# A change to a kernel

A Trainium2 kernel in Tile. Each change is traced through the code before it is run; then its result is given, and at the end why.

## The inputs

From the reference program:

~~~python
D_MODEL = 2048
BATCH = 1
SEQ = 512
DEPTH = 1
N_META = 16
CHUNK = 64
BLOCK = 128
PAD = BLOCK - N_META
CONV_W = 4
EPS = 1e-6
NEG = -1e30
DN_HEADS = 6
DN_DK = 128
DN_DV = 128
GLA_HEADS = 5
GLA_DK = 64
GLA_DV = 128
GLA_RANK = 16
GLA_NORMALIZER = 16.0
FOX_HEADS = 5
FOX_D = 128
DN_W = DN_HEADS * DN_DV
DN_KW = DN_HEADS * DN_DK
GLA_KW = GLA_HEADS * GLA_DK
GLA_W = GLA_HEADS * GLA_DV
FOX_W = FOX_HEADS * FOX_D
MIX_W = DN_W + GLA_W + FOX_W
DN_CONV_CH = 2 * DN_KW + DN_W
COL_SIZES = (DN_KW, DN_KW, DN_W, DN_W, DN_HEADS, DN_HEADS,
             GLA_KW, GLA_KW, GLA_W, GLA_W, GLA_RANK,
             FOX_W, FOX_W, FOX_W, FOX_W, FOX_HEADS)
IN_COLS = sum(COL_SIZES)
kernel_name = 'hymba_style_deltanet_gla_fox_hybrid'
_drawn_inputs = setup_inputs
def setup_inputs(seed: int = 0) -> dict:
    key = jax.random.key(seed)
    ks = jax.random.split(key, 16)
    f32 = jnp.float32
    x = jax.random.normal(ks[0], (BATCH, SEQ, D_MODEL), f32)
    meta_tokens = jax.random.normal(ks[1], (N_META, D_MODEL), f32)
    norm_w = 1.0 + 0.02 * jax.random.normal(ks[2], (DEPTH, D_MODEL), f32)
    w_in = jax.random.normal(ks[3], (DEPTH, D_MODEL, IN_COLS), f32) * D_MODEL ** -0.5
    conv_w = jax.random.normal(ks[4], (DEPTH, CONV_W, DN_CONV_CH), f32) * CONV_W ** -0.5
    a_log = jnp.log(jax.random.uniform(ks[5], (DEPTH, DN_HEADS), f32, 1.0, 16.0))
    dt = jnp.exp(jax.random.uniform(ks[6], (DEPTH, DN_HEADS), f32, math.log(1e-3), math.log(1e-1)))
    dt_bias = dt + jnp.log(-jnp.expm1(-dt))
    dn_norm_w = 1.0 + 0.02 * jax.random.normal(ks[7], (DEPTH, DN_DV), f32)
    w_gk2 = jax.random.normal(ks[8], (DEPTH, GLA_RANK, GLA_KW), f32) * GLA_RANK ** -0.5
    b_gk = 0.1 * jax.random.normal(ks[9], (DEPTH, GLA_KW), f32)
    gla_norm_w = 1.0 + 0.02 * jax.random.normal(ks[10], (DEPTH, GLA_DV), f32)
    b_f = 2.0 + 0.5 * jax.random.normal(ks[11], (DEPTH, FOX_HEADS), f32)
    w_out = jax.random.normal(ks[12], (DEPTH, MIX_W, D_MODEL), f32) * (MIX_W ** -0.5) * (2 * DEPTH) ** -0.5
    final_norm_w = 1.0 + 0.02 * jax.random.normal(ks[13], (D_MODEL,), f32)
    return {'x': x, 'meta_tokens': meta_tokens, 'norm_w': norm_w, 'w_in': w_in, 'conv_w': conv_w,
            'a_log': a_log, 'dt_bias': dt_bias, 'dn_norm_w': dn_norm_w, 'w_gk2': w_gk2,
            'b_gk': b_gk, 'gla_norm_w': gla_norm_w, 'b_f': b_f, 'w_out': w_out,
            'final_norm_w': final_norm_w}
def setup_inputs(seed=0):
    import zlib
    import numpy as np
    out = dict(_drawn_inputs(seed))
    spreads = {}
    factors = {'norm_w': 4.449,
     'a_log': 4.117,
     'dn_norm_w': 8.0,
     'b_gk': 5.891,
     'gla_norm_w': 8.0,
     'b_f': 4.113,
     'final_norm_w': 2.774}
    for name, (base, spread) in spreads.items():
        noise = np.random.default_rng([zlib.crc32(name.encode()), seed]).standard_normal(out[name].shape)
        drawn = base * np.exp(spread * noise) if base else spread * noise
        out[name] = jnp.asarray(drawn.astype(out[name].dtype))
    for name, factor in factors.items():
        out[name] = (out[name] * factor).astype(out[name].dtype)
    return out
~~~

## The kernel

This version passes the check below. Parts that the changes do not touch are left out, as marked.

~~~python
from contextlib import ExitStack
import concourse.bass as bass
import concourse.tile as tile
from concourse import mybir
from concourse._compat import with_exitstack
from concourse.masks import make_identity
F32 = mybir.dt.float32
F32R = mybir.dt.float32r
I32 = mybir.dt.int32
U8 = mybir.dt.uint8
BF16 = mybir.dt.bfloat16
AF = mybir.ActivationFunctionType
# ... lines 13 to 15 left out
P = 128
D = 2048
KT = D // P
NM = 16
S = 512
T = NM + S
# ... lines 22 to 27 left out
LOW = -87.0
DN_HEADS, GLA_HEADS, FOX_HEADS = 6, 5, 5
SH = 8
NK = 8
# ... lines 32 to 65 left out
GATE_COLS, COLS, BLOCK_OF = _cols()
NBLK = len(COLS) // P
@with_exitstack
def tile_hybrid_trunk(ctx, tc, xT, xtok, mtok, w_gate, w_in, w_out, w_dn, consts, lmask, fin_w, out, dbg=None):
# ... lines 70 to 75 left out
    wp = pool("wp", 2)
    six = pool("six", 14)
# ... lines 78 to 81 left out
    def row(name, dt=F32):
        return wk.tile([P, 3 + T], dt, tag="row", bufs=7, name=name)
    def t15(name, shape=(P, H, P), dt=F32):
        return wk.tile(list(shape), dt, tag="t15", bufs=6, name=name)
    V, A, G, PE = nc.vector, nc.scalar, nc.gpsimd, nc.tensor
# ... lines 87 to 90 left out
    ident = cst.tile([P, P], F32, name="ident")
    make_identity(nc, ident)
    ones = t15("ones", (P, P))
    G.memset(ones, 1.0)
    eps_c = cst.tile([P, 1], F32, name="eps_c")
    G.memset(eps_c, EPS)
    half_c = cst.tile([P, 2], F32, name="half_c")
    G.memset(half_c, 0.0)
    for e in range(2):
        G.memset(half_c[64 * e : 64 * e + 64, e : e + 1], 1.0)
    zero_c = cst.tile([P, 1], F32, name="zero_c")
    G.memset(zero_c, 0.0)
# ... lines 103 to 107 left out
    G.memset(gsc, 1.0)
    G.memset(gsc[:, 0:1], 0.0)
    G.memset(gsc[:, NM:].rearrange("p (b t) -> p b t", b=NB)[:, :, 0:1], 0.0)
# ... lines 111 to 119 left out
    def load_half(src, name, raw=None):
        if raw is None:
            raw = wp.tile([P, 1024], F32, tag="raw", name=f"raw{name}")
        nc.sync.dma_start(out=raw, in_=src)
        hi = wp.tile([P, 1024], F32R, tag="hi", name=f"whi{name}")
        lo = wp.tile([P, 1024], F32R, tag="lo", name=f"wlo{name}")
        split(raw, hi, lo)
        due[0] += rate[0]
        while due[0] > 0 and chores:
            cost = next(chores[0], None)
            if cost is None:
                chores.pop(0)
# ... lines 132 to 135 left out
    def split(raw, hi, lo):
        with tc.high_priority(offset=1000000):
            pace[0] = A.copy(hi, raw).ins
            pace[1] = V.tensor_tensor(out=lo, in0=raw, in1=hi.bitcast(F32), op=ALU.subtract).ins
            splits.append(pace[1])
            heads_.append(pace[0])
    pace, splits, heads_, waits = [None, None], [], [], []
    def paced(*ins):
        for x in ins:
            tc.add_manual_dep(x.ins, pace[x.ins.engine == pace[1].engine].name, mybir.DependencyInfo(
                mybir.DependencyClass.NoSync, mybir.DependencyReason.DATA), reason="paced")
    def load_rows(src, name):
        n = src.shape[-1]
        raw = row(f"raw{name}")[:, :n]
        nc.sync.dma_start(out=raw, in_=src)
        both = six.tile([P, 2, 512], F32R, tag="six", name=f"w{name}")
        hi, lo = both[:, 0, :n], both[:, 1, :n]
        split(raw, hi, lo)
        return hi, lo
    def part(name, n=512):
        return hp.tile([P, T], F32R, tag="x", name=name)[:, :n]
    order, later, sooner = [], [], []
    PLACE = {
        "pss00": (('gv', 3), 66),
        "pss01": (('gv', 3), 72),
        "pss02": (('gv', 3), 88),
        "pss03": (('gk', 2), 2),
        "pss04": (('gk', 2), 12),
# ... lines 164 to 181 stand in the diff
    head = {}
    def place(tile, mm):
        if tile in PLACE:
            key, n = PLACE.pop(tile)
            later.append((mm.ins, (key, n)))
    xh, xl = [], []
    rstd = cst.tile([P, T], F32, name="rstd")
    def inproj_part(ps, parts, k0, n, hi, lo, m=P):
        for j in range(n):
            k = k0 + j
            for wt, xx in ((hi, xh), (hi, xl), (lo, xh)):
                for p_, (t0, nt) in zip(ps, parts):
                    mm = PE.matmul(p_[:, :nt], wt[:, j * m : (j + 1) * m], xx[k][:, t0 : t0 + nt],
                                   start=(k == 0 and wt is hi and xx is xh),
                                   stop=(k == KT - 1 and wt is lo))
                    order.append(mm.ins)
    def inproj_begin(key, meta=True, first=0):
        b = BLOCK_OF[key]
        n = (T - first) // 2
        parts = [(first, n), (first + n, n)] if meta else [(NM, S)]
        ps = [psb.tile([P, 512], F32, tag="b", name=f"pp{b}_{i}") for i in range(len(parts))]
        return b, ps, parts
    done = {}
    def inproj(key, meta=True, first=0):
        if key not in done:
            b, ps, parts = inproj_begin(key, meta, first)
            head[key] = len(order)
            for half in range(2):
                inproj_part(ps, parts, 8 * half, 8, *load_half(w_in[b, half], f"{b}_{half}"))
            done[key] = [(p_[:, :n], t0, n) for p_, (t0, n) in zip(ps, parts)]
        return done.pop(key)
    NF = 4
    def first_quarter(i, q):
        return load_rows(w_in[BLOCK_OF["dz", i], q // 2][:, (q % 2) * 512 : (q % 2 + 1) * 512], f"{i}q{q}")
    def load_x(c):
        t = six.tile([P, 2, T], F32, tag="six", name=f"xs{c}")
        for j in range(2):
            k = 2 * c + j
            if c == 0:
                nc.sync.dma_start(out=t[:, j], in_=xT[:, k])
                if j == 0:
                    wq.append(first_quarter(0, 0))
            elif j == 0:
                nc.sync.dma_start(out=t, in_=xT[:, k : k + 2, :])
            xh.append(part(f"xh{k}", T))
            xl.append(part(f"xl{k}", T))
            A.activation(xh[k], t[:, j], AF.Copy, scale=nwc[:, k : k + 1])
            V.scalar_tensor_tensor(out=xl[k], in0=t[:, j], scalar=nwc[:, k : k + 1],
                                   in1=xh[k].bitcast(F32), op0=ALU.mult, op1=ALU.subtract)
    pw = psm.tile([P, 512], F32, tag="m", name="warm")
    for i in range(10):
        PE.matmul(pw[:, :P], ones, ones, start=True, stop=True)
    def first_part(ps, q, hi, lo, j):
        k = 4 * q + j
        for wt, xx in ((hi, xh), (hi, xl), (lo, xh)):
            mm = PE.matmul(ps[:, :S], wt[:, j * P : (j + 1) * P], xx[k][:, NM:T],
                      start=(k == 0 and wt is hi and xx is xh), stop=(k == KT - 1 and wt is lo))
        return mm
    begun = [inproj_begin(("dz", h), False)[1:] for h in range(NF)]
    for q in range(4):
        wq = []
        load_x(2 * q)
        for i in range(NF):
            if q + i > 0:
                wq.append(first_quarter(i, q))
            if i == 1:
                load_x(2 * q + 1)
        for j in range(4):
            for i in range(NF):
                mm = first_part(begun[i][0][0], q, *wq[i], j)
                if q + j + i == 0:
                    with tc.issue_after(mm.ins):
                        for _ in range(5):
                            PE.matmul(pw[:, :P], ones, ones, start=True, stop=True)
        if q == 1:
            more_constants()
    for h in range(NF):
        done["dz", h] = [(p_[:, :n], t0, n) for p_, (t0, n) in zip(*begun[h])]
    ssq = wk.tile([P, 5, 2], F32, tag="ssq", bufs=1, name="ssq")
    rsc = wk.tile([P, 5], F32, tag="rsc", bufs=1, name="rsc")
    G.memset(ssq, 1.0)
    for b in range(5):
        r = NM if b == 4 else P
        for c in range(2):
            t = wp.tile([P, 1024], F32, tag=("raw", "hi", "lo")[(2 * b + c) % 3], name=f"xt{b}{c}")
            src = mtok if b == 4 else xtok[b * P : (b + 1) * P]
            nc.sync.dma_start(out=t[:r], in_=src[:, c * 1024 : (c + 1) * 1024])
# ... lines 269 to 272 left out
    pr = [psm.tile([P, 512], F32, tag="m", name=f"pr{a}") for a in range(2)]
    for b in range(5):
        r = NM if b == 4 else P
        dg = t15(f"dg{b}", (P, P))
        V.tensor_scalar_mul(dg[:r, :r], ident[:r, :r], rsc[:r, b : b + 1])
        o = pr[1][:, :NM] if b == 4 else pr[0][:, b * P : (b + 1) * P]
        PE.matmul(o, ones[:r], dg[:r, :r], start=True, stop=True)
    A.copy(rstd[:, NM:], pr[0])
    A.copy(rstd[:, :NM], pr[1][:, :NM])
    wgr = wp.tile([P, 1024], F32, tag="raw", name="rawgate")
    nc.sync.dma_start(out=wgr, in_=w_gate)
    wg = []
    for i, tag in enumerate(("hi", "lo")):
# ... lines 286 to 289 left out
        wg.append(w3)
    def evac(parts, dst, off=0, rows=slice(0, P), scale=None):
        for p_, t0, n in parts:
            o = dst[rows, off + t0 : off + t0 + n]
            if scale is None:
                V.tensor_tensor(out=o, in0=p_[rows], in1=rstd[rows, t0 : t0 + n], op=ALU.mult)
            else:
                V.scalar_tensor_tensor(out=o, in0=p_[rows], scalar=scale, in1=rstd[rows, t0 : t0 + n],
                                       op0=ALU.mult, op1=ALU.mult)
    def silu(dst, src, name):
        n = src.shape[-1]
        t = row(f"st{name}")[:, :T]
        t = t[:, :n]
        G.tensor_scalar_max(t, src, LOW)
        A.activation(t, t, AF.Exp, scale=-1.0)
        A.activation(t, t, AF.Ln, bias=1.0)
        A.activation(t, t, AF.Exp, scale=-1.0)
        V.tensor_tensor(out=dst, in0=src, in1=t, op=ALU.mult)
    zs, triples = {}, {}
    def z_slot(kind, h):
        if (kind, h // 3) not in triples:
            triples[kind, h // 3] = six.tile([P, 3, T], F32, tag="six", name=f"zs{kind}{h // 3}")
        return triples[kind, h // 3][:, h % 3, :S]
    def gate_z(kind, h, t=None):
        parts = inproj((kind, h), meta=False)
        p_, t0, n = parts[0]
        z = row(f"z{kind}{h}")[:, :T]
        V.tensor_tensor(out=z[:, :S], in0=p_, in1=rstd[:, t0 : t0 + n], op=ALU.mult)
        if t is None:
            t = z_slot(kind, h) if kind == "dz" else z[:, :S]
        silu(t, z[:, :S], f"{kind}{h}")
        zs[kind, h] = t
        if kind == "gz":
            if h >= G1:
                r = row(f"zg{h}")[:, :S]
# ... lines 325 to 329 left out
    for h in range(NF):
        gate_z("dz", h)
    misc = row("misc")[:64, :T]
# ... lines 333 to 344 left out
    gcn = six.tile([48, T + 320], F32R, tag="six", name="gcn")
    glr, wgk = gcn[:, :T], gcn[:, T:]
    raw = row("rawgk")[:48, :320]
    nc.sync.dma_start(out=raw, in_=consts[:48, 101:421])
    whi = row("wghi", dt=F32R)[:48, :320]
    A.copy(whi, raw)
    V.tensor_scalar_mul(raw, raw, mcc[:48, 6:7])
    V.scalar_tensor_tensor(out=wgk, in0=whi.bitcast(F32), scalar=mcc[:48, 7:8], in1=raw, op0=ALU.mult, op1=ALU.add)
# ... lines 353 to 355 left out
    gw = six.tile([P, 3, T], F32, tag="six", name="gw")
# ... lines 357 to 359 left out
    def gates():
# ... lines 361 to 372 left out
        for b in range(NB):
            PE.transpose(pt[:, b * 17 : b * 17 + 17], ga[gr, NM + b * P : NM + (b + 1) * P], ident[gr, gr])
        PE.transpose(pt[:NM, 4 * 17 : 5 * 17], ga[gr, 0:NM], ident[gr, gr])
        V.tensor_copy(gcol[:, 0:4, :], pt[:, : 4 * 17].rearrange("p (b r) -> p b r", b=4))
        V.tensor_copy(gcol[:NM, 4, :], pt[:NM, 4 * 17 : 5 * 17])
    gates()
    dump("gcol", gcol[:, 0:4])
    KC = NK * P
    PAIRS = [(h, *b) for h in range(H1, FOX_HEADS) for b in (("fk", "fq"), ("fv", "fz"))][SKIP:]
    ti = drp.tile([len(PAIRS), 4, P, KC], F32, name="ti")
    tw = drp.tile([SH // 2, 4, P, 1024], F32, name="tw")
    zd = drp.tile([DN_HEADS + GLA_HEADS + FOX_HEADS - 1, P, S], F32, name="zd")
    def steps_of(jobs):
        for kind, out_, in_ in jobs:
            if kind:
                paced(G.dma_start(out=out_, in_=in_, accum_op=ALU.add, max_dma_last_dim=2048))
            else:
                paced(G.dma_start(out=out_, in_=in_))
            yield 1.6 if kind else 1
    def in_jobs(n):
        h, one, two = PAIRS[n]
        w = lambda key, half: w_in[BLOCK_OF[key, h], half][:, :KC]
        o = [ti[n, i] for i in range(4)]
        return [[(0, o[0], w(two, 0)), (0, o[2], w(one, 0)), (0, o[1], w(one, 0)), (0, o[3], w(one, 1))],
                [(1, o[0], w(two, 1)), (1, o[2], w(two, 0))], [(1, o[1], o[0])], [(1, o[3], o[1])]]
# ... lines 398 to 402 left out
    def jobs(*groups):
        for st in range(4):
            for g_ in groups:
                chores.append(steps_of(g_[st]))
    xt_ = {}
    def x_sums(ks):
        three = {}
        for k in ks:
            three[k] = six.tile([P, 3, T], F32R, tag="six", name=f"t_{k}")
            V.memset(three[k][:, 0, 0:1].bitcast(F32), 0.0)
        for k in ks:
            o3 = three[k]
            r1, r2 = row(f"xa{k}")[:, :T], row(f"xb{k}")[:, :T]
            nc.gpsimd.dma_start(out=r1, in_=xT[:, k])
            nc.gpsimd.dma_start(out=r2, in_=xT[:, k + 8])
# ... lines 418 to 426 left out
    def x_last():
        for k in range(NK):
            r = row(f"xe{k}")[:, :T]
            nc.gpsimd.dma_start(out=r.rearrange("p (i t) -> p i t", i=2), in_=xT[:, k : k + 9 : 8, HT:])
# ... lines 431 to 434 left out
            tc.add_manual_dep(x.ins, kqs[-1].name, mybir.DependencyInfo(
                mybir.DependencyClass.NoSync, mybir.DependencyReason.DATA), reason="behind")
# ... lines 437 to 439 left out
    def inproj_pair(n, c1, c2, tmp, each=None):
        h, one, two = PAIRS[n]
        b1, b2 = BLOCK_OF[one, h], BLOCK_OF[two, h]
        ta, tb = tmp[:, :HT], tmp[:, HT:]
        bank = lambda i: psb.tile([P, 512], F32, tag="b", name=f"pp{b1}_{i}")
        lo_, hi_, dead = slice(0, HT), slice(HT, T), slice(NM, HT)
        def product(p_, src, xx, first=False, cols=slice(0, HT)):
            third[0] += 1
            hi, lo = load_half(src, f"{b1}_{len(order)}", raws[0] if third[0] % 3 == 0 and 0 < n and h < FOX_HEADS - 1 else None)
            todo = [(hi, j, i) for j in range(NK) for i in range(2)] + [(lo, j, 0) for j in range(NK)]
# ... lines 450 to 455 stand in the diff
        head["pair", n] = len(order)
        xs_ = lambda ks, sl: [(xh[k][:, sl], xl[k][:, sl]) for k in ks]
        sums = lambda nm: [xt_[nm, k] for k in range(NK)]
        up, dn = range(NK), range(8, 8 + NK)
        a, b = bank("a"), bank("b")
        product(a, w_in[b1, 0], xs_(up, lo_), True)
        A.copy(ta, a[:, :HT])
        product(b, w_in[b1, 1], xs_(dn, lo_), True)
        V.tensor_tensor(out=c1[:, lo_], in0=b[:, :HT], in1=ta, op=ALU.add)
        product(a, ti[n, 1], sums("t2"))
        A.copy(tb, a[:, :HT])
        d = bank("d")
        product(d, ti[n, 0], sums("t1"), True)
        V.tensor_tensor(out=tb, in0=d[:, :HT], in1=tb, op=ALU.add)
        product(a, ti[n, 2], xs_(up, hi_))
        A.copy(ta, a[:, :HT])
        V.scalar_tensor_tensor(out=c2[:, hi_], in0=d[:, :HT], scalar=-1.0, in1=ta, op0=ALU.mult, op1=ALU.subtract)
        c = bank("c")
        product(c, ti[n, 3], xs_(dn, hi_), True)
        V.tensor_tensor(out=c1[:, hi_], in0=c[:, :HT], in1=tb, op=ALU.add)
        product(a, w_in[b2, 1], sums("t4"), cols=dead)
        A.activation(c2[:, dead], a[:, dead], AF.Copy, scale=-1.0)
    def conv_silu(key, blk, dst, meta=True):
        t0 = 0 if meta else NM
        pb = row(f"pb{blk}")
        if meta:
            G.memset(pb[:, 0:3], 0.0)
        evac(inproj(key, first=0 if meta else NM - 4), pb, off=3)
        c = row(f"cv{blk}")[:, t0:T]
# ... lines 485 to 490 left out
    heads = ([("dz", h) for h in range(DN_HEADS)] + [("gz", h) for h in range(GLA_HEADS)]
# ... lines 492 to 496 left out
    raw = {}
    def first_sums():
        for j in pairs:
            a, b = (zs[heads[2 * j + i]] for i in range(2))
            raw[j] = r = dict(a11=a[:, t0], a12=b[:, t0], a21=a[:, t1], a22=b[:, t1], s1=zr[j][:, 2, :256], s3=a[:, t1])
            G.tensor_tensor(out=r["s1"], in0=r["a22"], in1=r["a21"], op=ALU.subtract)
            G.tensor_tensor(out=r["s3"], in0=r["a11"], in1=r["a21"], op=ALU.subtract)
# ... lines 504 to 506 left out
    def dn_keys(g):
        st = {}
        hs = range(H * g, H * g + H)
        kT = six.tile([P, H, T], F32, tag="six", name=f"kT{g}")
        def decays():
            gb = six.tile([P, H, T], F32, tag="six", name=f"gb{g}")
# ... lines 513 to 518 left out
        kd = six.tile([P, NN, P], F32, tag="six", name=f"kd{g}")
        at = six.tile([P, NN, P], F32, tag="six", name=f"at{g}")
        an = six.tile([P, NN, P], F32, tag="six", name=f"an{g}")
# ... lines 522 to 577 left out
        st.update(kT=kT, kd=kd, at=at, an=an, kdm=kdm, anm=anm, br=br, nbg=nbg)
        return st
    def dn_inverse(g, st):
        an, anm = st["an"], st["anm"]
        ab_ = six.tile([NN * 4 + H, 1280], F32, tag="six", name=f"ab{g}")
# ... lines 583 to 605 left out
        iv = six.tile([P, 4, NN, 32], F32, tag="six", name=f"iv{g}")
# ... lines 607 to 611 left out
        for o, x in ((um.rearrange("p h c -> p (h c)"), xm.rearrange("p h c -> p (h c)")),
                     (uc.rearrange("p n c -> p (n c)"), xc.rearrange("p n c -> p (n c)"))):
            waits.append((V.transpose(o, x).ins, len(splits) + SP[g], splits))
# ... lines 615 to 632 left out
        uf = six.tile([P, NN, P], F32, tag="six", name=f"uf{g}")
        G.memset(uf, 0.0)
        for r in range(4):
            s = slice(32 * r, 32 * r + 32)
            x = A.copy(uf[s, :, s], uc[s])
            if g == 1:
                waits.append((x.ins, len(splits) + SP[g] + 1, heads_))
# ... lines 640 to 663 left out
        vp = six.tile([P, NN, P], F32, tag="six", name=f"vp{g}")
# ... lines 665 to 679 left out
    def dn_queries(g, st):
        qT = six.tile([P, H, T], F32, tag="six", name=f"qT{g}")
# ... lines 682 to 684 left out
    def dn_mix(g, st):
        kT, kd, at, uf, qT, vp = (st[k] for k in ("kT", "kd", "at", "uf", "qT", "vp"))
        br, nbg = st["br"], st["nbg"]
        py = psm.tile([P, 512], F32, tag="m", name=f"pym{g}")
# ... lines 689 to 800 left out
    def gla_pair(p):
        R = P if p < 2 else 64
        ne = 2 if p < 2 else 1
        qk = six.tile([P, 3, T], F32, tag="six", name=f"gqk{p}")
        kT, qT, gc = qk[:R, 0], qk[:R, 1], qk[:R, 2]
# ... lines 806 to 812 left out
        vt3 = six.tile([P, 3, T], F32, tag="six", name=f"gvt{p}")
# ... lines 814 to 838 left out
        at = ats[0]
# ... lines 840 to 842 left out
        G.tensor_tensor(out=prod, in0=kT[:, NM:], in1=qT[:, NM:], op=ALU.mult)
# ... lines 844 to 898 left out
        G.tensor_tensor(out=d4, in0=d4, in1=k4, op=ALU.mult)
# ... lines 900 to 913 left out
        qd = kT[:, NM:]
        A.activation(qd, gc[:, NM:], AF.Exp, scale=SC)
        G.tensor_tensor(out=qd, in0=qd, in1=qT[:, NM:], op=ALU.mult)
# ... lines 917 to 919 left out
        for e in range(ne):
            rr = slice(64 * e, 64 * e + 64)
            mm = PE.matmul(p0[rr, :P], km[:, rr], vm[:, e], start=True, stop=True)
            place(f"pg0{p}", mm)
# ... lines 924 to 927 left out
        for b in range(NB - 1):
            pn = psm.tile([P, 512], F32, tag="m", name=f"pgn{p}{b}")
            for e in range(ne):
                rr = slice(64 * e, 64 * e + 64)
                mm = PE.matmul(pn[rr, :P], kdt[:, b, rr], vt[:, e, b * P : (b + 1) * P], start=True, stop=True)
                place(f"pgn{p}{b}", mm)
# ... lines 934 to 936 left out
            ss.append(sn)
        po = [psm.tile([P, 512], F32, tag="m", name=f"pgo{p}{e}") for e in range(ne)]
        for e in range(ne):
            for b in range(NB):
                bs = slice(b * P, (b + 1) * P)
                mm = PE.matmul(po[e][:, bs], at[:, e * NB + b, :], vt[:, e, bs], start=b == 0, stop=False,
                               skip_group_check=True)
                place(f"pgo{p}", mm)
        for b in range(NB):
            bs = slice(b * P, (b + 1) * P)
            for e in range(ne):
                rr = slice(64 * e, 64 * e + 64)
                PE.matmul(po[e][:, bs], qd[rr, bs], ss[b][rr, :], start=False, stop=b == NB - 1,
                          skip_group_check=True)
        for e in range(ne):
# ... lines 952 to 957 left out
            on = qk[:, e, :S]
# ... lines 959 to 961 left out
            for b in range(NB):
                mm = PE.transpose(pt[:, b * P : (b + 1) * P], on[:, b * P : (b + 1) * P], ident)
                place(f"pgt{p}{e}", mm)
            if 2 * p + e < G1:
                z = vt[:, e]
                nc.sync.dma_start(out=z, in_=zd[DN_HEADS + 2 * p + e])
                V.scalar_tensor_tensor(out=on, in0=pt, scalar=glw[:, 0:1], in1=z, op0=ALU.mult, op1=ALU.mult)
            else:
                A.activation(on, pt, AF.Copy, scale=glw[:, 0:1])
            nc.sync.dma_start(out=zd[DN_HEADS + 2 * p + e], in_=on)
    ahead_, first_, zrow = {}, {}, []
    def claim(h):
        for n in ("vf", "zfz"):
            first_[n] = row(f"{n}{h}")[:, :T]
            V.memset(first_[n][:, 0:1], 0.0)
    def fetch(i):
        if i < 6:
            if i % 3 == 0:
                zrow.append(six.tile([P, 3, S], F32, tag="six", name=f"zp{i}"))
            paced(nc.sync.dma_start(out=zrow[-1][:, i % 3], in_=zd[SH + i]))
    def fox_head(h):
        if h not in ahead_:
            ahead_[h] = six.tile([P, 3, T], F32, tag="six", name=f"fqk{h}")
        qk = ahead_.pop(h)
        kT, qT = qk[:, 0], qk[:, 2]
        def values(v):
            pv = psm.tile([P, 512], F32, tag="m", name=f"pvf{h}")
            for b in range(NB):
                PE.transpose(pv[:, b * P : (b + 1) * P], v[:, bsl(b)], ident)
            vhi, vlo = (row(f"v{n}{h}", dt=F32R)[:, :S] for n in ("hi", "lo"))
            v3 = t15(f"v3{h}", (P, P))
# ... lines 993 to 996 left out
            G.tensor_copy(v4, v[:, 0:NM].unsqueeze(1).to_broadcast([P, 2 * NB, NM]))
            pw = psm.tile([P, 512], F32, tag="m", name=f"pwf{h}")
            PE.transpose(pw[:, :P], v4.rearrange("p b t -> p (b t)"), ident)
# ... lines 1000 to 1003 left out
        if h < H1:
            evac(inproj(("fk", h)), kT)
            v = row(f"vf{h}")[:, :T]
            evac(inproj(("fv", h)), v)
            x_sums(XSUM.get(3, ()))
            evac(inproj(("fq", h), meta=False), qT, scale=float(P) ** -0.5)
        else:
            n = 2 * (h - H1) - SKIP
            if n >= 0:
                inproj_pair(n, kT, qT, qk[:, 1])
                G.tensor_tensor(out=kT, in0=kT, in1=rstd, op=ALU.mult)
                V.scalar_tensor_tensor(out=qT[:, NM:], in0=qT[:, NM:], scalar=float(P) ** -0.5, in1=rstd[:, NM:],
                                       op0=ALU.mult, op1=ALU.mult)
            v, zr = first_.pop("vf"), first_.pop("zfz")
            inproj_pair(n + 1, v, zr, qk[:, 1], fetch if h == FOX_HEADS - 1 else None)
            G.tensor_tensor(out=v, in0=v, in1=rstd, op=ALU.mult)
            vhi, vlo, v3, vm = values(v)
            G.tensor_tensor(out=zr[:, NM:], in0=zr[:, NM:], in1=rstd[:, NM:], op=ALU.mult)
        if h + 1 < FOX_HEADS:
            ahead_[h + 1] = six.tile([P, 3, T], F32, tag="six", name=f"fqk{h + 1}")
            V.memset(ahead_[h + 1][:, 1, 0:1], 0.0)
        cc = six.tile([P, 2 * T + S], F32, tag="six", name=f"fc{h}")
        z = cc[:, T + S : T + 2 * S]
        if h < H1:
            raws.append(six.tile([P, 1024], F32, tag="six", name="raw3"))
            V.memset(raws[0][:, 0:1], 0.0)
            gate_z("fz", h)
            evac(inproj(("fk", H1)), ahead_[H1][:, 0])
            evac(inproj(("fq", H1), meta=False), ahead_[H1][:, 2], scale=float(P) ** -0.5)
# ... lines 1033 to 1044 left out
        G.affine_select(out=cm, in_=cb[:, NM:].rearrange("p (b t) -> p b t", b=NB), pattern=[[0, NB], [-1, P]],
                        base=0, channel_multiplier=1, compare_op=ALU.is_ge, fill=BIG)
        mt = t15(f"fmt{h}", (P, NB, 2, NM), F32R)
        pm = row(f"ptm{h}", dt=F32R)[:, :S]
        G.tensor_copy(pm, zero_c.to_broadcast([P, S]))
        hi, lo = (six.tile([P, 3, T], F32R, tag="six", name=f"fp{n}{h}") for n in ("hi", "lo"))
        p3 = t15(f"fp3{h}", (P, P))
        for b in range(NB):
            m = NM + b * P
            ts = bsl(b)
            pa = psm.tile([P, 512], F32, tag="m", name=f"pfa{h}{b}")
            pd = psm.tile([P, 512], F32, tag="m", name=f"pfd{h}{b}")
            PE.matmul(pa[:, :m], qT[:, ts], kT[:, :m], start=True, stop=True)
            PE.matmul(pd[:, :P], qT[:, ts], kT[:, ts], start=True, stop=True)
            pr = row(f"fp{h}{b}")[:, :T]
            sm = wk.tile([P, 4], F32, tag="fsm", name=f"fsm{h}{b}")
            V.tensor_tensor_reduce(out=pr[:, :m], in0=pa[:, :m], in1=cb[:, :m], scale=1.0, scalar=-3e38,
                                   op0=ALU.subtract, op1=ALU.max, accum_out=sm[:, 0:1])
            V.tensor_tensor_reduce(out=pr[:, m : m + P], in0=pd[:, :P], in1=cm[:, b], scale=1.0, scalar=sm[:, 0:1],
                                   op0=ALU.subtract, op1=ALU.max, accum_out=sm[:, 1:2])
            V.tensor_scalar_mul(sm[:, 2:3], sm[:, 1:2], -1.0)
            A.activation(pr[:, : m + P], pr[:, : m + P], AF.Exp, bias=sm[:, 2:3], accum_out=sm[:, 3:4])
            V.reciprocal(sm[:, 0:1], sm[:, 3:4])
            V.tensor_scalar_mul(mt[:, b, 0], pr[:, :NM], sm[:, 0:1])
            V.scalar_tensor_tensor(out=mt[:, b, 1], in0=pr[:, :NM], scalar=sm[:, 0:1],
                                   in1=mt[:, b, 0].bitcast(F32), op0=ALU.mult, op1=ALU.subtract)
# ... lines 1071 to 1077 stand in the diff
            V.tensor_tensor(out=lo[:, :n, bs], in0=x, in1=hi[:, :n, bs].bitcast(F32), op=ALU.subtract)
            if b == 3:
                A.copy(p3, px[:, 3 * P :])
        pw = psm.tile([P, 512], F32, tag="m", name=f"pfw{h}")
        PE.transpose(pw[:, :P], mt.bitcast(F32).rearrange("p b i t -> p (b i t)"), ident)
# ... lines 1083 to 1086 left out
        for jb in range(3):
            js, qs = slice(jb * P, (jb + 1) * P), slice(jb * P, S)
            for i, (v_, p_) in enumerate(((vhi, hi), (vhi, lo), (vlo, hi))):
                PE.matmul(po[:, qs], v_[:, js], p_[:, jb, qs], start=(jb + i == 0), stop=False)
# ... lines 1091 to 1100 left out
    def ahead(g, i):
        for n in AHEAD.get((g, i), ()):
            if isinstance(n, tuple):
# ... lines 1104 to 1106 left out
    for g in range(2):
        for h in range(max(NF, H * g), H * g + H):
            gate_z("dz", h)
# ... lines 1110 to 1119 left out
        for h in range(H * g, H * g + H):
            nc.sync.dma_start(out=zd[h], in_=zs["dz", h])
# ... lines 1122 to 1124 left out
    for h in range(DN_HEADS):
        dump(f"odn{h}", zs["dz", h])
    kq = [six.tile([P, 3 * S], F32, tag="six", name=f"kq{i}") for i in range(2)]
    for t in kq:
        G.memset(t, 0.0)
    kts += [kq[0][:, :S], kq[0][:, S : 2 * S]]
    qts += [kq[0][:, 2 * S :], kq[1][:, :S]]
    ats.append(kq[1][:, S:].rearrange("p (n t) -> p n t", t=P))
# ... lines 1133 to 1142 left out
        dump(f"ofx{h}", zs["fz", h])
    for x, n, list_ in waits:
        tc.add_manual_dep(x, list_[n].name, mybir.DependencyInfo(
            mybir.DependencyClass.NoSync, mybir.DependencyReason.DATA), reason="behind")
# ... lines 1147 to 1156 stand in the diff
    zr = []
    def load_zr():
        for i in range(SH):
            if i % 2 == 0:
                zr.append(six.tile([P, 3, S], F32, tag="six", name=f"zr{i // 2}"))
# ... lines 1162 to 1167 left out
    def split_o(i):
        z = zs[plain[i]]
        if i < 6:
            z = zrow[i // 3][:, i % 3]
        elif i < NP - 1:
            z = row(f"zp{i}")[:, :S]
            nc.sync.dma_start(out=z, in_=zd[SH + i])
        hi, lo = part(f"oh{i}"), part(f"ol{i}")
        made = A.copy(hi, z), sub(lo, z, hi.bitcast(F32))
        if i > 1:
            paced(*made)
        oparts[i] = hi, lo
    ops = {}
    def operand(n):
        for j in pairs:
            t, r = part(f"{n}_{j}"), raw[j][n]
            paced(A.copy(t[:, t0], r), sub(t[:, t1], r, t[:, t0].bitcast(F32)))
# ... lines 1185 to 1188 left out
    def begin(tb, cc, load=True):
        if not free:
            t = six.tile([P, 3, 512], F32, tag="six", name=f"accs{len(acc)}")
            free.extend(t[:, i] for i in range(3))
        acc[tb, cc] = free.pop(0)
        if load:
# ... lines 1195 to 1201 stand in the diff
        nc.sync.dma_start(out=raw, in_=w_out[3, kp])
        for j in range(2):
            hi, lo = part(f"wlh{kp}{j}"), part(f"wll{kp}{j}")
            split(raw[:, j * 512 : (j + 1) * 512], hi, lo)
            wl[2 * kp + j] = hi, lo
    def add(tb, cc, p_, c=slice(0, 512), op=ALU.add):
        a = acc[tb, cc][:, c]
        V.tensor_tensor(out=a, in0=a, in1=p_[:, c], op=op)
    ss = wk.tile([P, 4, 5], F32, tag="fss", bufs=1, name="fss")
    rr = wk.tile([P, 4], F32, tag="frs", bufs=1, name="frs")
    def square(tb, cc, c=slice(0, 512), n=0):
        sq = row(f"sqf{tb}{cc}{n}")
        A.activation(sq[:, c], acc[tb, cc][:, c], AF.Square, accum_out=ss[:, tb, cc + n : cc + n + 1])
    def weigh(tb, cc):
        G.tensor_tensor(out=acc[tb, cc], in0=acc[tb, cc], in1=fw[cc], op=ALU.mult)
    def run(pa, cc, kp, first, last):
        w = halves(load_half(w_out[cc, kp], f"o{cc}_{kp}"))
        for j in range(2):
            for tb in range(4):
                mms(pa[tb], oparts[2 * kp + j], w[j], slice(tb * P, (tb + 1) * P), first and j == 0, last and j == 1)
# ... lines 1222 to 1225 left out
    def differences():
        for j in pairs:
            r = raw[j]
            paced(V.scalar_tensor_tensor(out=r["a11"], in0=r["s1"], scalar=-1.0, in1=r["a11"], op0=ALU.mult,
                                         op1=ALU.subtract))
            r["s2"] = r["a11"]
    rest = lambda a, b: [split_o(i) for i in range(a, b)]
    steps = [lambda a=a: rest(a, min(a + 2, EARLY)) for a in range(2, EARLY, 2)] + [load_zr]
    steps.append(lambda: (first_sums(), rest(EARLY, EARLY + 1)))
# ... lines 1235 to 1240 stand in the diff
        pa = banks(psb, f"pa{cc}")
        for kp in range(EARLY // 2):
            run(pa, cc, kp, kp == 0, kp == EARLY // 2 - 1)
            if steps:
                steps.pop(0)()
        for tb in range(4):
            add(tb, cc, pa[tb])
    for f in steps:
        f()
    for j in pairs:
        r = raw[j]
# ... lines 1252 to 1257 stand in the diff
    nw = [0]
    def load_s(src, name):
        nw[0] += 1
        if nw[0] < 0 or nw[0] % 3:
            return load_half(src, name)
        raw = six.tile([P, 1024], F32, tag="six", name=f"raw{name}")
        nc.sync.dma_start(out=raw, in_=src)
        hi, lo = (six.tile([P, 1024], F32R, tag="six", name=f"w{i}{name}") for i in ("hi", "lo"))
        split(raw, hi, lo)
        return hi, lo
    def product(p_, n, weights, first, last):
        for j in pairs:
            w = halves(load_s(weights(j), f"{n}{j}"))
            for k in range(4):
                tb, c = k // 2, k % 2
                mms(p_[k], ops[n, j], w[c], slice(tb * P, (tb + 1) * P), first and j == 0, last and j == pairs[-1])
    def take(p_, h, J):
        for k in range(4):
            add(2 * h + k // 2, 2 * J + k % 2, p_[k], op=ALU.subtract if J else ALU.add)
# ... lines 1277 to 1279 left out
    pa, pb = banks(psb, "pq"), banks(psm, "pr")
    product(pa, "a11", lambda j: w_dn[0, 2 * j], True, True)
    take(pa, 0, 0)
    product(pb, "a12", lambda j: w_dn[0, 2 * j + 1], True, True)
    take(pb, 0, 0)
    product(pa, "s2", lambda j: tw[j, 1], False, True)
    take(pa, 0, 1)
# ... lines 1287 to 1289 left out
    product(pa, "s3", lambda j: tw[j, 2], False, True)
    take(pa, 1, 1)
    product(pb, "s4", lambda j: w_dn[1, 2 * j + 1], False, True)
    take(pb, 0, 1)
    product(pa, "a22", lambda j: tw[j, 3], False, True)
    take(pa, 1, 0)
    fw = []
    for c in range(4):
        f = part(f"fw{c}").bitcast(F32)
        nc.scalar.dma_start(out=f, in_=fin_w[c * 512 : (c + 1) * 512].partition_broadcast(P))
        fw.append(f)
    for cc in range(4):
        pa = banks(psb if cc % 2 else psm, f"pt{cc}")
        kps = [(NP // 2 - 1,)] * 3 + [range(NP // 2)] * (3 - 3) + [range(LAST // 2)]
        kps = kps[cc]
        for kp in kps:
            run(pa, cc, kp, kp == kps[0], kp == kps[-1])
# ... lines 1307 to 1310 left out
        for tb in range(4):
            add(tb, cc, pa[tb])
# ... lines 1313 to 1318 left out
    for tb in range(4):
        cuts = 2 if tb == 3 else 1
        for n in range(cuts):
            c = slice(0, 512) if cuts == 1 else slice(CUT, 512) if n else slice(0, CUT)
            p_ = psm.tile([P, 512], F32, tag="m", name="pz") if n else pa[tb]
# ... lines 1324 to 1341 left out
def _layout(x, meta_tokens, norm_w, w_in, conv_w, a_log, dt_bias, dn_norm_w, w_gk2, b_gk,
# ... lines 1343 to 1346 left out
    x, w_in, w_out = (np.asarray(a) for a in (x, w_in, w_out))
# ... lines 1348 to 1394 left out
~~~

## The check

Each version is built for the chip and then run in the instruction-level simulator with its race detector on. The run must end, and the outputs must be finite and agree with the reference within bounds. A version can fail by a data race, a semaphore race, a deadlock, NaN or inf, wrong values, a read of memory that it has not written, or a refusal by the build. The simulator fills memory that was never written with NaN and refuses most reads of bytes that still belong to an earlier tile. Tile gives a tile its slot at its first write; tiles of one tag take their slots in the order in which the code first writes them, while other ready work may be reordered; a deadlock over slots is found when the kernel is built.

## Change 1, to the kernel above

~~~diff
--- before.py
+++ after.py
@@ -164,18 +164,38 @@
         "pss05": (('gk', 2), 22),
         "pss06": (('gk', 2), 32),
         "pg00": (('gk', 2), 60),
-        "pss10": (('fk', 0), 92),
-        "pss11": (('fv', 0), 2),
-        "pss12": (('fv', 0), 17),
-        "pss13": (('fv', 0), 27),
-        "pss14": (('fv', 0), 38),
-        "pss15": (('fv', 0), 49),
-        "pss16": (('fv', 0), 60),
-        "pg01": (('fv', 0), 86),
+        "pss10": (('fk', 0), 84),
+        "pss11": (('fk', 0), 90),
+        "pss12": (('fv', 0), 16),
+        "pss13": (('fv', 0), 30),
+        "pss14": (('fv', 0), 42),
+        "pss15": (('fv', 0), 55),
+        "pss16": (('fv', 0), 65),
+        "pg01": (('fv', 0), 92),
         "pss23": (('fk', 1), 60),
         "pss24": (('fk', 1), 80),
         "pss25": (('fk', 1), 90),
         "pgo2": (('pair', 0), 8),
+        "pfx00": (('pair', 0), 172),
+        "pfx01": (('pair', 0), 210),
+        "pfx02": (('pair', 0), 248),
+        "pfx03": (('pair', 0), 286),
+        "pfx10": (('pair', 2), 44),
+        "pfx11": (('pair', 2), 82),
+        "pfx12": (('pair', 2), 120),
+        "pfx13": (('pair', 2), 158),
+        "pfx20": (('pair', 3), 106),
+        "pfx21": (('pair', 3), 144),
+        "pfx22": (('pair', 3), 182),
+        "pfx23": (('pair', 3), 220),
+        "pfx30": (('pair', 5), 100),
+        "pfx31": (('pair', 5), 138),
+        "pfx32": (('pair', 5), 176),
+        "pfx33": (('pair', 5), 214),
+        "pfx40": (('pa', 0), 46),
+        "pfx41": (('pa', 0), 79),
+        "pfx42": (('pa', 0), 112),
+        "pfx43": (('pa', 0), 145),
     }
     def behind(mm, n):
         later.append((mm.ins, len(order) + n))
@@ -450,6 +470,8 @@
             for i, (wt, j, part_) in enumerate(todo):
                 m = PE.matmul(p_[:, cols], wt[:, j * P : (j + 1) * P], xx[j][part_][:, cols],
                               start=first and i == 0, stop=i == len(todo) - 1, skip_group_check=True)
+                if i == 0 and n + len(order) > head["pair", n]:
+                    later.append((m.ins, len(order) - (1 if len(order) == head["pair", n] else NK + 1)))
                 order.append(m.ins)
             if each:
                 each((len(order) - head["pair", n]) // (3 * NK) - 1)
@@ -1071,7 +1093,8 @@
             V.tensor_scalar_mul(pr[:, NM : m + P], pr[:, NM : m + P], sm[:, 0:1])
             px = psm.tile([P, 512], F32, tag="m", name=f"pfx{h}{b}")
             for jb in range(b + 1):
-                PE.transpose(px[:, jb * P : (jb + 1) * P], pr[:, NM + jb * P : NM + (jb + 1) * P], ident)
+                mm = PE.transpose(px[:, jb * P : (jb + 1) * P], pr[:, NM + jb * P : NM + (jb + 1) * P], ident)
+                place(f"pfx{h}{b}", mm)
             n = min(b + 1, 3)
             x, bs = px[:, : n * P].rearrange("p (j t) -> p j t", j=n), slice(b * P, (b + 1) * P)
             A.copy(hi[:, :n, bs], x)
@@ -1147,10 +1170,6 @@
     for mm, n in sooner:
         tc.add_manual_dep(order[head["gv", 1] + n], mm.name, mybir.DependencyInfo(
             mybir.DependencyClass.NoSync, mybir.DependencyReason.DATA), reason="sooner")
-    for mm, n in later:
-        n = head[n[0]] + n[1] if isinstance(n, tuple) else n
-        tc.add_manual_dep(mm, order[n].name, mybir.DependencyInfo(
-            mybir.DependencyClass.NoSync, mybir.DependencyReason.DATA), reason="behind")
     while chores:
         if next(chores[0], None) is None:
             chores.pop(0)
@@ -1195,7 +1214,8 @@
             nc.gpsimd.dma_start(out=acc[tb, cc], in_=xtok[tb * P : (tb + 1) * P, cc * 512 : (cc + 1) * 512])
     def mms(p_, o, w, s, first, last):
         for n, (o_, w_) in enumerate(((o[0], w[0]), (o[0], w[1]), (o[1], w[0]))):
-            PE.matmul(p_, o_[:, s], w_, start=(first and n == 0), stop=(last and n == 2), skip_group_check=True)
+            mm = PE.matmul(p_, o_[:, s], w_, start=(first and n == 0), stop=(last and n == 2), skip_group_check=True)
+            order.append(mm.ins)
     halves = lambda w: [[t[:, j * 512 : (j + 1) * 512] for t in w] for j in range(2)]
     def load_last(kp):
         raw = wp.tile([P, 1024], F32, tag="raw", name=f"rawl{kp}")
@@ -1235,6 +1255,7 @@
     steps += [lambda: operand("a11"), lambda: operand("a12"), differences, lambda: operand("s2"),
               lambda: operand("s1"), lambda: rest(EARLY + 1, NP)]
     rest(0, 2)
+    head["pa", 0] = len(order)
     for cc in range(3):
         for tb in range(4):
             begin(tb, cc)
@@ -1252,6 +1273,10 @@
         paced(V.scalar_tensor_tensor(out=r["a12"], in0=r["a12"], scalar=-1.0, in1=r["s2"], op0=ALU.mult,
                                      op1=ALU.subtract))
         r["s4"] = r["a12"]
+    for mm, n in later:
+        n = head[n[0]] + n[1] if isinstance(n, tuple) else n
+        tc.add_manual_dep(mm, order[n].name, mybir.DependencyInfo(
+            mybir.DependencyClass.NoSync, mybir.DependencyReason.DATA), reason="behind")
     operand("s3")
     operand("s4")
     operand("a22")
~~~

### Trace

1. Hunks, in order.
 - PLACE: seven retimed pss1x entries and pg01; twenty new keys pfx00 to pfx43 behind ('pair', 0/2/3/5) and ('pa', 0).
 - `product`: the first matmul of each product gets an entry in `later`.
 - fox_head: the transposes into `px` (tag m, psm) call `place`.
 - The `later` loop moves from before the chores loop to after the `a12` step.
 - `mms`: its matmuls join `order`.
 - `head["pa", 0]` is set before the first cc loop.
 No tile, shape, dtype or DMA is added; the change consists of scheduling edges only.

2. Direction of an edge. `tc.add_manual_dep(mm, order[n].name, ...)` with reason "behind" puts mm after order[n], the same direction as `paced`. NoSync adds no semaphore, and every new edge joins two TensorE instructions. The Trainium skill's TensorE page says matmuls start and complete in program order, so an edge can only alter the schedule. No race follows from that. The question is whether an edge closes a cycle.

3. Retimed pss1x and pg01. They still lie behind fk0 and fv0, and a meta inproj has 16*3*2 = 96 entries, so 84, 90, 16 to 65 and 92 are inside. Their consumers are in left-out lines, so nothing more can be decided there.

4. The new edge in `product`. For pair 0, product 0, `n + len(order) > head["pair", n]` is 0+L > L, false: no edge. For n > 0, product 0: `len(order) - 1`, the last earlier entry. For later products: `len(order) - (NK + 1)`, nine back. A product has 16 + 8 = 24 matmuls, so nine back is index 15 of the previous product, its last `hi` matmul. All these edges point to earlier code. No cycle by themselves, but they chain the products together.

5. Moved loop. `PLACE.pop(tile)` fires on the first transpose of each px only. `head["pa", 0] = len(order)` precedes the moved loop, so the key exists. cc in range(3) appends 3*(EARLY//2)*24 entries. EARLY is in left-out lines; with 6 there are 216, above 145. An index error is not shown.

6. Which pairs belong to which head? In fox_head with `h < H1`, `ahead_[H1]` is used directly after only `ahead_[h + 1]` is made, so H1 = 1. That branch also evacuates ("fk", H1) and ("fq", H1), the first pair of PAIRS, so SKIP = 1. Hence head 1 runs pair 0, head 2 pairs 1 and 2, head 3 pairs 3 and 4, head 4 pairs 5 and 6.

7. Where does ('pair', 0)+172 land? Products in inproj_pair: a, b, a(ti 1), d, a(ti 2), c, a(dead): seven, so 168 entries. The next visible writer of `order` is pair 1 in fox_head(2). So pfx00 is behind pair 1 index 4, pfx01 behind 42, pfx02 behind 80, pfx03 behind 118. Head 0's softmax is thus held into pair 1, a pair of head 2.

8. Does pair 1 up to index 80 need something that head 0's softmax must finish first? Indices 0-23 are product 0 into bank a; 24-47 bank b; 48-71 bank a again, with `product(a, ti[n, 1], sums("t2"))` and first=False; 72-95 bank d. Between the two uses of a stands `A.copy(ta, a[:, :HT])`. So index 48 waits for that copy, which must read a first. By step 4 index 72 is behind 72-9 = 63, in the second use of a. So index 80 waits for the copy.

9. What does that copy write? `ta = tmp[:, :HT]`, tmp = `qk[:, 1]`, qk = `ahead_.pop(2)` = tile fqk2, tag six. Its first write is `V.memset(ahead_[h + 1][:, 1, 0:1], 0.0)` in fox_head(1), so the copy waits for fqk2 to hold a slot.

10. Does six have a slot for fqk2? `six = pool("six", 14)`. First writes go in code order, so fqk2 comes after head 0's fphi0 and fplo0, whose first writes are `A.copy(hi[:, :n, bs], x)` and the subtraction at b=0. These need only pfx00, behind pair 1 index 4, which touches no fqk2: reachable. Held at that point:
 - the x sums: `sums` needs `xt_[nm, k]` for k in range(8), one [P,3,T] tile for each k, read until pair 6's `sums("t4")`: 8;
 - raw3, memset in fox_head(0), passed to load_half for n > 0 and h < 4: 1;
 - fqk0, whose kT and qT head 0 still reads at b=3: 1;
 - fqk1, which holds head 1's kT and qT: 1;
 - fc0, the mask and gate tile: 1;
 - fphi0 and fplo0, read by the products after the b loop: 2.
 Sum: 14. fqk2 would be the fifteenth and needs a release.

11. Which of these can be released first? The x sums and raw3 are read by pair 1 and after it. fqk1 is read by head 1's scores; those write tag-m tiles after all head 0's m tiles in code. fphi0, fplo0 and fc0 last past pfx03 (fc0's z and masks serve through b=3). The earliest is fqk0, after `PE.matmul(pa[:, :m], qT[:, ts], kT[:, :m], ...)` and the pd matmul of b=3.

12. When can pfa03 be written? Tag m is first written in code order: pfa02, pfd02, pfx02, pfa03, pfd03. So pfa03 comes after pfx02 begins, and pfx02 is behind pair 1 index 80.

13. The ring: pair 1 index 80 -> index 72 -> index 63 -> index 48 -> `A.copy(ta, a)` -> fqk2's slot -> fqk0's release -> pfa03 and pfd03 -> pfx02 -> pair 1 index 80. Each arrow is a printed line or a slot rule. Before the change pfx02 had no `later` edge, so head 0 could finish, fqk0 was released and fqk2 took its slot: consistent with the passing kernel having exactly 14.

14. Can something break it? An inproj between pair 0 and pair 1 would shift the index, but those would have to be in left-out lines or in the main calls; the remaining fox keys all go through pairs. A smaller live set would also break it, but the eight sums are required by the printed `product` calls. The kq, gqk and gvt tiles of the GLA pairs could only add to the fourteen.

15. The other heads. Head 1: pair 2 indices 44 to 158; pair 2 uses fqk2 as tmp, already placed. fqk3 is first needed by pair 3. Head 2: pair 3 indices 106, 144, then pair 4 indices 14, 52; fqk4 is needed by pair 5. Head 3: pair 5 indices 100, 138, then pair 6 indices 8, 46, with no fqk5. These leave a pair between the softmax and the next fqk; only head 0 has the overlap. Head 4 behind pa: index 79 falls in cc=1 if EARLY is 6 and needs acc tiles in six, but the x sums are free by then; no failure is shown.

16. Weighing. No memory access, operand or accumulation changed, so values, races and unwritten reads are not in question. The ring in step 13 is a slot cycle met when the schedule is built, independent of timing if the fourteen holders are as counted. The remaining doubt is the left-out lines that could change the count or the order. The forecast is a deadlock found at build, at pfx02 against fqk2.

Verdict before the run: it deadlocks (chance of passing: 27 in 100).

### Result

The version deadlocked.

~~~text
DeadlockException: Deadlock detected!
Tile fqk2_8142 (needed by I-8143, InstMemset from kernel.py::1046) is waiting for a slot of tag 'six' of pool 'six' (bufs=14); all of that tag's slots are held by fc0_7467, fphi0_7797, fplo0_7798, fqk0_7140, fqk1_7465, raw3_7468, t_0_5944, t_1_5946, t_2_5948, t_3_6737, t_4_6739, t_5_6741, t_6_7370, t_7_7372.
Tile whi47_3624_8392 (needed by I-8394, InstTensorCopy from kernel.py::138) is waiting for a slot of tag 'hi' of pool 'wp' (bufs=2); all of that tag's slots are held by whi47_3576_8330, whi47_3600_8362.
Tile raw48_3720_8519 (needed by I-8520, InstDMACopy from kernel.py::123) is waiting for a slot of tag 'raw' of pool 'wp' (bufs=2); all of that tag's slots are held by raw47_3648_8423, raw47_3672_8454.
If the tiles on a line above must be live at the same time, raise bufs= for their tag or give some of them another tag.
  line 1416, in kernel: with tile.TileContext(nc, schedule_with_timeline_sim=True) as tc:
~~~

## Trying a fix

Steps 7 to 13 of the trace found this ring. The message's fourteen holders are those counted in step 10, from `fc0`, `fphi0`, `fplo0` and `fqk0` to `t_7`, with `fqk2` as the fifteenth. The faulty lines are head 0's marks, of which 248 lies past pair 1 index 47.

~~~diff
--- before.py
+++ after.py
@@ -177,8 +177,8 @@
         "pss25": (('fk', 1), 90),
         "pgo2": (('pair', 0), 8),
-        "pfx00": (('pair', 0), 172),
-        "pfx01": (('pair', 0), 210),
-        "pfx02": (('pair', 0), 248),
-        "pfx03": (('pair', 0), 286),
+        "pfx00": (('pair', 0), 96),
+        "pfx01": (('pair', 0), 134),
+        "pfx02": (('pair', 0), 172),
+        "pfx03": (('pair', 0), 210),
         "pfx10": (('pair', 2), 44),
         "pfx11": (('pair', 2), 82),
~~~

All four marks keep their spacing of 38, and the last falls on pair 1 index 42, before index 48 needs the copy into `fqk2`. Head 0 can then read `fqk0` for the last time and release it. No tile is added. Heads 1 to 3 show no such overlap. The risk is a second ring, hidden so far, at head 4's `pa` marks or in left-out row claims. Chance of passing: 76 in 100.

The patched version passed the check.

The run confirms that earlier marks for head 0 break the ring, and no second fault showed at head 4's marks or in the row claims. It does not test each mark alone, nor was the patched version run on a chip. The patch cures the fault. It keeps the number of edges but gives four of them earlier targets: by step 7's count `pfx00` and `pfx01` now stand behind pair 0, and `pfx02` and `pfx03` behind pair 1 indices 4 and 42. What it gives up is holding head 0's transposes until later in pair 1.

"The faulty lines are head 0's marks" is too wide: 172 and 210 fall on indices 4 and 42, and 286 is outside the ring. Moving `pfx02` alone below index 48 is another likely place to mend.

## Why change 1 failed

The rule is Tile's slot order: tiles of one tag are first written in code order, and a new tile of a tag whose slots are all held waits for a release. A scheduling edge that delays the reader before that release must not point behind work that itself needs the waiting tile. In the kernel before the change, no edge held head 0's transposes, so they could run and fqk0 could be released whatever pair 1 was waiting for.

On a chip. The build stops while the instructions are being ordered, so no program exists and nothing reaches a chip.

The trace in hindsight. Step 13 decided it, with steps 8 to 12 behind it. The message settles step 14's doubts about a smaller live set or extra GLA tiles.

Step 15 is false in "These leave a pair between the softmax and the next fqk". Head 1's marks end in pair 2 and fqk3 is the scratch of pair 3; head 2's end in pair 4 and fqk4 is the scratch of pair 5. No pair lies between. What protects them is that the marks fall before the work that needs the next tile, which for head 0's `pfx02` was not so.

Step 5's EARLY of 6 was a guess, and step 7's contiguity rested on left-out lines.

To carry over. When a scheduling edge delays an instruction that must run before a tile is released, check whether its target waits, directly or through other work such as copies and reused banks, for a later tile of the same tag. Count the live tiles against `bufs` at that point.
